# A change to a kernel

A Trainium2 kernel in Tile. Each change is traced through the code before it is run; then its result is given, and at the end why.

## The inputs

From the reference program:

~~~python
D_MODEL = 1024
BATCH = 1
SEQ = 512
DEPTH = 1
CHUNK = 64
Q_BLOCK = 128
DA_HEADS = 4
DA_HEAD_DIM = 64
DA_WIDTH = DA_HEADS * 2 * DA_HEAD_DIM
SB_HEADS = 8
SB_HEAD_DIM = 64
SB_WIDTH = SB_HEADS * SB_HEAD_DIM
MIX_WIDTH = DA_WIDTH + SB_WIDTH
IN_WIDTH = 3 * DA_WIDTH + 3 * SB_WIDTH
REL_BUCKETS = 32
REL_MAX_DIST = 128
N_GROUPS = 4
EXPERTS_PER_GROUP = 8
N_EXPERTS = N_GROUPS * EXPERTS_PER_GROUP
TOP_K = 2
EXPERT_HIDDEN = 512
MOE_BLOCK = 256
EPS = 1e-6
kernel_name = "hymba_diff_stickbreak_hmoe_block"
_drawn_inputs = setup_inputs
def setup_inputs(seed: int = 0) -> dict:
    key = jax.random.key(seed)
    ks = jax.random.split(key, 24)
    f32 = jnp.float32
    nrm = lambda k, shape, s: jax.random.normal(k, shape, f32) * s
    gain = lambda k, shape: 1.0 + 0.02 * jax.random.normal(k, shape, f32)
    return {
        "x": jax.random.normal(ks[0], (BATCH, SEQ, D_MODEL), f32),
        "g_attn": gain(ks[1], (DEPTH, D_MODEL)),
        "w_in": nrm(ks[2], (DEPTH, D_MODEL, IN_WIDTH), D_MODEL ** -0.5),
        "qn_g": gain(ks[3], (DEPTH, DA_HEAD_DIM)),
        "kn_g": gain(ks[4], (DEPTH, DA_HEAD_DIM)),
        "lam_q1": nrm(ks[5], (DEPTH, DA_HEAD_DIM), 0.1),
        "lam_k1": nrm(ks[6], (DEPTH, DA_HEAD_DIM), 0.1),
        "lam_q2": nrm(ks[7], (DEPTH, DA_HEAD_DIM), 0.1),
        "lam_k2": nrm(ks[8], (DEPTH, DA_HEAD_DIM), 0.1),
        "subln_g": gain(ks[9], (DEPTH, 2 * DA_HEAD_DIM)),
        "sb_out_g": gain(ks[10], (DEPTH, SB_HEAD_DIM)),
        "rel_bias": nrm(ks[11], (REL_BUCKETS, DA_HEADS), 0.5),
        "w_o": nrm(ks[12], (DEPTH, MIX_WIDTH, D_MODEL), MIX_WIDTH ** -0.5),
        "g_ffn": gain(ks[13], (DEPTH, D_MODEL)),
        "w_router_g": nrm(ks[14], (DEPTH, D_MODEL, N_GROUPS), D_MODEL ** -0.5),
        "b_router_g": nrm(ks[15], (DEPTH, N_GROUPS), 0.01),
        "w_router_e": nrm(ks[16], (DEPTH, D_MODEL, N_EXPERTS), D_MODEL ** -0.5),
        "b_router_e": nrm(ks[17], (DEPTH, N_EXPERTS), 0.01),
        "w1": nrm(ks[18], (DEPTH, N_EXPERTS, D_MODEL, EXPERT_HIDDEN), D_MODEL ** -0.5),
        "w3": nrm(ks[19], (DEPTH, N_EXPERTS, D_MODEL, EXPERT_HIDDEN), D_MODEL ** -0.5),
        "w2": nrm(ks[20], (DEPTH, N_EXPERTS, EXPERT_HIDDEN, D_MODEL), EXPERT_HIDDEN ** -0.5),
    }
def setup_inputs(seed=0):
    import zlib
    import numpy as np
    out = dict(_drawn_inputs(seed))
    spreads = {}
    factors = {'qn_g': 2.784,
     'kn_g': 3.315,
     'lam_q1': 64.0,
     'subln_g': 10.544,
     'sb_out_g': 8.513,
     'b_router_g': 64.0,
     'b_router_e': 29.975,
     'g_ffn': 5.13}
    for name, (base, spread) in spreads.items():
        noise = np.random.default_rng([zlib.crc32(name.encode()), seed]).standard_normal(out[name].shape)
        drawn = base * np.exp(spread * noise) if base else spread * noise
        out[name] = __import__('jax').numpy.asarray(drawn.astype(out[name].dtype))
    for name, factor in factors.items():
        out[name] = (out[name] * factor).astype(out[name].dtype)
    return out
~~~

## The kernel

This version passes the check below. Parts that the changes do not touch are left out, as marked.

~~~python
from contextlib import ExitStack
import numpy as np
import concourse.bass as bass
import concourse.tile as tile
from concourse import mybir
from concourse._compat import with_exitstack
F32 = mybir.dt.float32
F32R = mybir.dt.float32r
BF16 = mybir.dt.bfloat16
I32 = mybir.dt.int32
U32 = mybir.dt.uint32
AF = mybir.ActivationFunctionType
ALU = mybir.AluOpType
AX = mybir.AxisListType
PSUM = bass.MemoryType.PSUM
DRAM = bass.MemoryType.DRAM
P = 128
SEQ = 512
D = 1024
NT = SEQ // P
KC = D // P
NE = 32
HID = 512
# ... lines 24 to 30 stand in the diff
    def add(self, gen):
        self.gens.append(gen)
    def later(self, n, fn):
        self.due.append((self.tick + n, fn))
# ... lines 35 to 39 left out
    def step(self):
        self.tick += 1
        now = sorted((d for d in self.due if d[0] <= self.tick), key=lambda d: d[0])
        self.due = [d for d in self.due if d[0] > self.tick]
        for _, fn in now:
            fn()
        while self.gens:
            try:
                next(self.gens[0])
                return True
            except StopIteration:
                self.gens.pop(0)
        return False
    def fill(self, n):
        for _ in range(n):
            self.step()
    def flush(self):
        while self.due:
            now, self.due = sorted(self.due, key=lambda d: d[0]), []
            for _, fn in now:
                fn()
@with_exitstack
def tile_block(ctx: ExitStack, tc: tile.TileContext, a: dict, out: bass.AP):
    nc = tc.nc
    const = ctx.enter_context(tc.tile_pool(name="const", bufs=1, side="left"))
    dram = ctx.enter_context(tc.tile_pool(name="dram", bufs=1, space=DRAM))
    psum = ctx.enter_context(tc.tile_pool(name="psum", bufs=2, space=PSUM))
# ... lines 67 to 72 stand in the diff
    mixh = pool_mx.tile([P, NT, KC, P], F32R, name="mixh")
    mixl = pool_mx.tile([P, NT, KC, P], F32R, name="mixl")
    pool_mx.seal()
    pool_ht = tc.alloc_tile_pool(name="ht", bufs=1, side="right", reuse_waits="tile")
    ctx.enter_context(tc.manual_schedule())
    wv = Weave()
    x_in = a["x"][0].rearrange("(t p) d -> t p d", p=P)
# ... lines 80 to 86 stand in the diff
        x_t += [xt2[:, 0], xt2[:, 1]]
    g_tile = quad("kl", F32).rearrange("p a b c -> p a (b c)")
    g_all = g_tile[:, 0]
    r_tile = quad("kl", F32).rearrange("p a b c -> p a (b c)")
    oh_rel, vneg = r_tile[0:32, 0, 0:640], r_tile[0:4, 1, 0:640]
    COLS = {}
    for j in range(2):
# ... lines 94 to 129 stand in the diff
    ones_f = const.tile([P, P], F32, name="ones_f")
    nc.vector.memset(ones_f, 1.0)
    nc.gpsimd.affine_select(ident, ones_f, pattern=[[1, P]], compare_op=ALU.is_equal, fill=0.0,
                            base=0, channel_multiplier=-1)
    neg_half = const.tile([P, 8], F32, name="neg_half")
    nc.gpsimd.memset(neg_half, -0.5)
    def rstd_of(dst, ss, n, w):
        nc.vector.tensor_scalar(ss, ss, 1.0 / n, EPS, op0=ALU.mult, op1=ALU.add)
        nc.gpsimd.tensor_tensor(dst, ss, neg_half[:, :w], op=ALU.pow)
    hTh = pool_ht.tile([P, NT, KC, P], F32R, name="hTh")
    hTl = pool_ht.tile([P, NT, KC, P], F32R, name="hTl")
    sqs = [quad("kh", F32).rearrange("p a b c -> p a (b c)") for _ in range(2)]
    sqs = [sqs[t // 2][:, t % 2] for t in range(NT)]
    rs0 = const.tile([P, NT], F32, name="rs0")
    def square(t):
        ss = const.tile([P, 1], F32, tag="ss1", name="ss1", bufs=2)
        nc.scalar.activation(sqs[t], x_t[t], AF.Square, accum_out=ss)
        rstd_of(rs0[:, t:t + 1], ss, D, 1)
    def scale(t):
        for h in range(2):
            cs = slice(h * 512, h * 512 + 512)
            nc.vector.scalar_tensor_tensor(sqs[t][:, cs], x_t[t][:, cs], rs0[:, t:t + 1], g_all[:, cs],
                                           op0=ALU.mult, op1=ALU.mult)
    def turn_x(t, *between):
        for h in range(2):
            pb = bank("tr")
            for k in range(4):
                c = (4 * h + k) * P
                nc.tensor.transpose(pb[:, k * P:(k + 1) * P], sqs[t][:, c:c + P], ident)
            ph = pb.rearrange("p (k t) -> p k t", k=4)
            dh = hTh[:, t, 4 * h:4 * h + 4]
            nc.scalar.copy(dh, ph)
            for f in between[h:h + 1]:
# ... lines 163 to 168 stand in the diff
    high[0](), high[1](), low[0]()
    scale(0)
    square(1)
    low[1]()
    turn_x(0, high[2], high[3])
# ... lines 174 to 212 stand in the diff
        for f in todo or []:
            f()
    def rows_bundles(lh, ll, w, t0, pb, order, first_k=True, last_k=True):
        wh, wl = w
        for u in range(2):
            for n, k in enumerate(order):
                st, sp = first_k and n + u == 0, last_k and n == len(order) - 1 and u == 1
                for x, y, first, last in ((ll, wh, st, False), (lh, wl, False, False), (lh, wh, False, sp)):
                    nc.tensor.matmul(pb[:, u], lhsT=x[:, t0 + u, k], rhs=y[:, k], start=first, stop=last,
                                     skip_group_check=True)
                if n % 2 == 1:
                    yield
    def cols_bundles(w, c, pb):
        wh, wl = w
        cs = slice(c * P, (c + 1) * P)
        for k in range(KC):
            nc.tensor.matmul(pb, lhsT=wl[:, k, cs], rhs=hTh[:, :, k], start=(k == 0), stop=False)
            nc.tensor.matmul(pb, lhsT=wh[:, k, cs], rhs=hTl[:, :, k], start=False, stop=False)
            nc.tensor.matmul(pb, lhsT=wh[:, k, cs], rhs=hTh[:, :, k], start=False, stop=(k == KC - 1))
# ... lines 232 to 236 left out
    def put_q(qs, src, gain=None):
# ... lines 238 to 241 left out
        def low():
            for e in range(2):
                hi, lo = halves(e)
                nc.vector.scalar_tensor_tensor(qs(lo, e), src(hi), g[e], qs(hi, e).bitcast(F32), op0=ALU.mult,
                                               op1=ALU.subtract)
        wv.chain((1, low))
    def put_k(kh, kl, src, gain=None):
# ... lines 249 to 252 left out
        def low():
            for e in range(2):
                hi, lo = halves(e)
                nc.vector.scalar_tensor_tensor(kl(hi, e), src(hi), g[e], kh(hi, e).bitcast(F32), op0=ALU.mult,
                                               op1=ALU.subtract)
# ... lines 258 to 266 left out
        for t0 in (0, 2):
# ... lines 268 to 270 left out
    def make_sb(i, n, res):
# ... lines 272 to 275 left out
        for c in range(2):
            pb = bank("mm")
            yield from cols_bundles(split[i], c, pb)
            src = lambda rows, pb=pb: pb[rows]
# ... lines 280 to 284 left out
    def make_da(i, n, res):
# ... lines 286 to 289 left out
        for t0 in (0, 2):
# ... lines 291 to 302 left out
            def turn(t0=t0, sq=sq):
# ... lines 304 to 309 left out
                src = lambda rows: pt[rows]
                if n == "q":
                    put_q(lambda r, e: res["q"][r, e, :, cs], src, gqk[:, 0:1])
                else:
                    put_k(lambda r, e: res["k"][0][r, e, :, cs], lambda r, e: res["k"][1][r, e, :, cs], src,
                          gqk[:, 1:2])
            wv.chain((1, total), (4, norm), (3, turn))
    def mix_out(*parts):
        for dh, dl, pb, gain in parts:
            nc.scalar.activation(dh, pb, AF.Copy, scale=gain)
        def low():
            for dh, dl, pb, gain in parts:
                nc.vector.scalar_tensor_tensor(dl, pb, gain, dh.bitcast(F32), op0=ALU.mult, op1=ALU.subtract)
        wv.chain((1, low))
    def scores(r, c, e, i):
        n = (i + 1) * P
        kh, kl = r["k"]
        q = r["q"][:, e, c, i * P:(i + 1) * P]
        pb = bank("sc")
# ... lines 329 to 340 stand in the diff
        ss = const.tile([P, 8], F32, tag="ho", name="ho", bufs=2)[:, :groups]
        rs = const.tile([P, 8], F32, tag="hr", name="hr", bufs=2)[:, :groups]
        nc.scalar.activation(sq, src, AF.Square)
        def total():
            nc.vector.reduce_sum(ss, sq, axis=AX.X)
            rstd_of(rs, ss, width, groups)
# ... lines 347 to 360 stand in the diff
            nc.gpsimd.affine_select(nsig[:, i * P:n], nsig[:, i * P:n], pattern=[[-1, P]],
                                    compare_op=ALU.is_gt, fill=1.0, base=0, channel_multiplier=1)
            nc.gpsimd.affine_select(sig[:, i * P:n], sig[:, i * P:n], pattern=[[-1, P]],
                                    compare_op=ALU.is_gt, fill=0.0, base=0, channel_multiplier=1)
            rev = nsig[:, n::-1]
            nc.vector.tensor_tensor_scan(rev, rev, ones_f[:, 0:1].to_broadcast([P, n + 1]), 1.0,
                                         op0=ALU.mult, op1=ALU.mult)
# ... lines 368 to 374 stand in the diff
                for u in range(2):
# ... lines 376 to 382 stand in the diff
                    for t in range(NT):
                        nc.tensor.transpose(pb[:, t * P:(t + 1) * P],
                                            o[:, 2 * t:2 * t + 2].rearrange("p e d -> p (e d)"), ident)
# ... lines 386 to 400 stand in the diff
        lp = const.tile([P, 64], F32, name="lam_p")
        for i in range(2):
            nc.vector.scalar_tensor_tensor(lp, lamv[:, 2 * i], 1.0, lamv[:, 2 * i + 1], op0=ALU.mult,
                                           op1=ALU.mult, accum_out=s2[:, i:i + 1])
# ... lines 405 to 412 stand in the diff
            mn = const.tile([P, 2], F32, tag="mn", name="mn", bufs=4)
            sm = const.tile([P, 2], F32, tag="sm", name="sm", bufs=4)
            rc = const.tile([P, 2], F32, tag="rc", name="rc", bufs=4)
            cf = const.tile([P, 1], F32, tag="cf", name="cf", bufs=4)
# ... lines 417 to 423 stand in the diff
                nc.scalar.activation(e[:, :n], e[:, :n], AF.Exp, bias=mn[:, m:m + 1], scale=-1.0,
                                     accum_out=sm[:, m:m + 1])
                p.append(e)
            ps[i, h] = (p, sm, rc, cf)
        def combine(i, h):
            n = (i + 1) * P
            p, sm, rc, cf = ps[i, h]
            nc.vector.reciprocal(rc, sm)
            nc.vector.scalar_tensor_tensor(cf, sm[:, 0:1], neg_lam, rc[:, 1:2], op0=ALU.mult, op1=ALU.mult)
# ... lines 433 to 439 stand in the diff
                outs[i // 2] = pool_at.tile([P, 2, 2, P], F32, tag="on", name="on", bufs=2)
            po, o = pos[i // 2][:, h, i % 2], outs[i // 2][:, h, i % 2]
            w = ws.pop((i, h))
# ... lines 443 to 445 left out
            nc.scalar.activation(o, po, AF.Copy, scale=ps.pop((i, h))[2][:, 0:1])
            if i % 2 == 1 and h == 1:
                o4 = outs[i // 2].rearrange("p h u d -> p (h u) d")
                sq = pool.tile([P, 4, P], F32, tag="osq", name="osq", bufs=1)
                def turn():
                    pb = bank("tr", (P, 2, 2, P))
                    for hh in range(2):
                        for u in range(2):
                            nc.tensor.transpose(pb[:, hh, u], o4[:, 2 * hh + u], ident)
                    ts_ = slice(i - 1, i + 1)
# ... lines 456 to 534 stand in the diff
    def load_parts(p):
        keys = [(n, h, e) for n in ("w1", "w3", "w2") for h in range(2) for e in range(2)]
        t = {}
        for n, h, e in keys:
            t[n, h, e] = ring_tile()
            if n != "w2":
                nc.sync.dma_start(t[n, h, e], (w1 if n == "w1" else w3)[2 * p + e, h])
            else:
                src = w2c if p == NP - 1 else w2
                nc.sync.dma_start(t[n, h, e].rearrange("p (j d) -> p j d", j=4 if p == NP - 1 else 2),
# ... lines 545 to 555 stand in the diff
    gf_bc = h2t
    gf = a["g_ffn"]
    nc.sync.dma_start(gf_bc, bass.AP(tensor=gf.tensor, offset=gf.offset, ap=[[0, P], [1, D]]))
    wr = pool_r.tile([P, KC, 36], F32, name="wr")
    rbias = pool_r.tile([P, 36], F32, name="rbias")
    raw_r = {}
    for n, c0, w in (("w_router_g", 0, 4), ("w_router_e", 4, 32)):
        raw_r[n] = pool_r.tile([P, 2, 4 * w], F32, name=f"raw_{n}")
# ... lines 564 to 597 stand in the diff
    rstd2 = pool_r.tile([P, NT], F32, name="rstd2")
    sq2 = pool_r.tile([P, 512], F32, name="sq2")
    def half_done(t, h):
        xh = xs[:, t, h * 512:(h + 1) * 512]
        nc.scalar.activation(sq2, xh, AF.Square, accum_out=ssq[:, t, h:h + 1])
        pb = bank("tr")
        xp = xh.rearrange("p (b r) -> p r b", r=4)
        for r in range(4):
            nc.tensor.transpose(pb[:, r * P:(r + 1) * P], xp[:, r], ident)
        x2T[2 * t + h] = pool_raw.tile([P, 4, P], F32, tag="w_raw", name="x2T", bufs=4)
        nc.scalar.copy(x2T[2 * t + h], pb.rearrange("p (k t) -> p k t", k=4))
    def norm_done(t):
        ss = const.tile([P, 1], F32, tag="ss1", name="ss1", bufs=2)
        nc.vector.tensor_tensor(ss, ssq[:, t, 0:1], ssq[:, t, 1:2], op=ALU.add)
        rstd_of(rstd2[:, t:t + 1], ss, D, 1)
    def logits(t):
        pl = bank("sc", (P, 36))
        for k in range(KC):
            nc.tensor.matmul(pl, lhsT=x2T[2 * t + k // 4][:, k % 4], rhs=wr[:, k], start=(k == 0), stop=(k == KC - 1))
        nc.vector.scalar_tensor_tensor(lg[:, t], pl, rstd2[:, t:t + 1], rbias, op0=ALU.mult, op1=ALU.add)
    def make_h2(t, eng):
        hs = h2t.rearrange("p (h c) -> p h c", h=2)
        for h in range(2):
            nc.vector.scalar_tensor_tensor(
                hs[:, h].rearrange("p (r b) -> p r b", r=4),
                xs[:, t, h * 512:(h + 1) * 512].rearrange("p (b r) -> p r b", r=4),
                rstd2[:, t:t + 1], gf_all[:, h], op0=ALU.mult, op1=ALU.mult)
        for h in range(2):
# ... lines 626 to 654 stand in the diff
    desc = tmp([P, 4], "desc")
    nc.gpsimd.iota(desc, pattern=[[-1, 4]], base=4, channel_multiplier=0, allow_small_or_imprecise_dtypes=True)
# ... lines 657 to 660 left out
    before = tmp([P, P], "before", BF16)
    nc.gpsimd.affine_select(before, ones_f, pattern=[[1, P]], compare_op=ALU.is_gt, fill=0.0,
# ... lines 663 to 670 left out
    nc.vector.tensor_tensor(ge, lgg, gmb, op=ALU.subtract)
# ... lines 672 to 716 left out
    def dispatch(oh, gt):
# ... lines 718 to 738 left out
        def finish():
# ... lines 740 to 749 left out
            for e in range(2):
                rows = slice(64 * e, 64 * e + 64)
# ... lines 752 to 774 left out
        pb = bank("tr", (P, 4, P))
# ... lines 776 to 781 left out
        nc.scalar.activation(yh, py, AF.Copy, scale=gsl)
        nc.vector.scalar_tensor_tensor(yl, py, gsl, yh.bitcast(F32), op0=ALU.mult, op1=ALU.subtract)
# ... lines 784 to 786 left out
        py = [bank("sc") for _ in range(2)]
# ... lines 788 to 800 left out
    def combine_half(y, oht, c, store=False):
        yh, yl = y
        for t_ in range(NT):
# ... lines 804 to 806 left out
            acc = xs[:, t_, c * 512:(c + 1) * 512]
# ... lines 808 to 816 left out
    nc.vector.tensor_tensor(e2[:, :, 0], m8[:, :, 1], m8[:, :, 0], op=ALU.subtract)
    nc.scalar.activation(e2[:, :, 0], e2[:, :, 0], AF.Exp)
    nc.vector.scalar_tensor_tensor(den, e2[:, :, 0], 1.0, gs, op0=ALU.add, op1=ALU.mult)
    nc.vector.reciprocal(den, den)
    nc.vector.tensor_tensor(e2[:, :, 1], e2[:, :, 0], den, op=ALU.mult)
    nc.vector.tensor_tensor(a12[:, 0], a12[:, 0], den.unsqueeze(2).to_broadcast([P, NT, NE]), op=ALU.mult)
    nc.vector.tensor_tensor(a12[:, 1], a12[:, 1], e2[:, :, 1:2].to_broadcast([P, NT, NE]), op=ALU.mult)
    nc.vector.tensor_tensor(gate, a12[:, 0], a12[:, 1], op=ALU.add)
# ... lines 825 to 827 left out
    nc.vector.tensor_scalar(cint, cmax, -1.0, None, op0=ALU.add)
# ... lines 829 to 831 left out
    nc.vector.tensor_tensor(gate_hl[:, :, :, 1], gate, gate_hl[:, :, :, 0].bitcast(F32), op=ALU.subtract)
    turner = small([P, NT, P + 4], "turner", F32R)
    nc.vector.tensor_copy(turner[:, :, :P], ident.unsqueeze(1).to_broadcast([P, NT, P]))
    pool_r.release()
    pool_raw.release()
    work = tc.alloc_tile_pool(name="work", bufs=1, side="left", reuse_waits="tile")
    def overflow():
        n = len(slots)
        turn = [0]
        def spare():
            turn[0] += 1
            return slot_tile(ring[0] + (turn[0] - 1) % (n - 12))
        with tc.If(rounds > 0):
            with tc.For_i(0, rounds, 1):
                nc.vector.tensor_scalar(rank, rank, -float(SLOTS), None, op0=ALU.add)
                with tc.For_i(0, NP, 1) as iv:
                    rk, gt = wk("ork", [P, NT, 2]), wk("ogt", [P, NT, 2, 2])
                    nc.vector.tensor_copy(rk, rank[:, :, bass.ds(iv * 2, 2)])
                    nc.vector.tensor_copy(gt, gate_hl[:, :, bass.ds(iv * 2, 2)].bitcast(F32))
# ... lines 851 to 854 left out
                    def fetch(n, h, e):
                        t[n, h, e] = spare()
                        if n == "w2":
                            nc.sync.dma_start(t[n, h, e].rearrange("p (j d) -> p j d", j=2),
                                              w2[bass.ds(iv * 2 + e, 1), h].rearrange("o p j d -> p (o j) d"))
                        else:
                            src = w1 if n == "w1" else w3
                            nc.sync.dma_start(t[n, h, e],
                                              src[bass.ds(iv * 2 + e, 1), h].rearrange("o p f -> p (o f)"))
# ... lines 864 to 883 left out
    for p in range(NP):
# ... lines 885 to 895 left out
        else:
            for nxt in ahead if p == 0 else load_parts(p + 1):
                pass
        sl = hidden(tiles, d)
        nd = None if p >= NP - 2 else pair_dispatch(p + 1)
        g = nd["gather"]() if nd else iter(())
        run(*([combine_half(prev[0], prev[1], 0)] if prev else []), (next(g) for _ in range(4 if nd else 0)))
# ... lines 903 to 906 left out
        if not last:
            prev = outputs(tiles, ht, d["gsl"]), d["oht"]
            tiles, d = nxt, nd
    yh, yl = new_y()
    for c in range(2):
        py = bank("sc")
        for j in range(4):
            for e in range(2):
                nc.tensor.matmul(py[64 * e:64 * e + 64], lhsT=ht[:, j, 64 * e:64 * e + 64],
# ... lines 916 to 925 stand in the diff
           (1, 17), (2, 18), (3, 19), (4, 20), (5, 21), (6, 22), (7, 23), (8, 24), (12, 25), (16, 26),
           (23, 27), (32, 28), (46, 29), (64, 30), (91, 31)]
def rel_onehot():
    rel = np.arange(-511, 129)
    oh = np.zeros((32, 640), np.float32)
    for i, (s, b) in enumerate(_STARTS):
# ... lines 932 to 934 left out
_INS = ['x', 'g_attn', 'w_in', 'qn_g', 'kn_g', 'lam_q1', 'lam_k1', 'lam_q2', 'lam_k2', 'subln_g',
        'sb_out_g', 'rel_bias', 'w_o', 'g_ffn', 'w_router_g', 'b_router_g', 'w_router_e', 'b_router_e',
        'w1', 'w3', 'w2']
def kernel(**inputs):
    import concourse.bacc as bacc
    from concourse.bass_utils import run_bass_kernel_spmd
# ... lines 941 to 952 left out
~~~

## The check

Each version is built for the chip and then run in the instruction-level simulator with its race detector on. The run must end, and the outputs must be finite and agree with the reference within bounds. A version can fail by a data race, a semaphore race, a deadlock, NaN or inf, wrong values, a read of memory that it has not written, or a refusal by the build. The simulator fills memory that was never written with NaN and refuses most reads of bytes that still belong to an earlier tile. Tile gives a tile its slot at its first write; tiles of one tag take their slots in the order in which the code first writes them, while other ready work may be reordered; a deadlock over slots is found when the kernel is built.

## Change 1, to the kernel above

~~~diff
--- before.py
+++ after.py
@@ -24,7 +24,6 @@
 SLOTS = 64
 EPS = 1e-6
 BIG = 1e30
-N_E1 = 12
 class Weave:
     def __init__(self):
         self.gens, self.due, self.tick = [], [], 0
@@ -67,6 +66,7 @@
     def bank(tag, shape=(P, 512), name=None):
         return psum.tile(list(shape), F32, tag=tag, name=name or f"ps_{tag}")
     pool_w8 = tc.alloc_tile_pool(name="w8", bufs=1, side="left", reuse_waits="tile")
+    pool_q8 = tc.alloc_tile_pool(name="q8", bufs=1, side="left", reuse_waits="tile")
     pool_raw = tc.alloc_tile_pool(name="raw", bufs=1, side="left", reuse_waits="tile")
     pool_at = tc.alloc_tile_pool(name="at", bufs=1, side="left", reuse_waits="tile")
     pool_mx = tc.alloc_tile_pool(name="mx", bufs=1, side="right", reuse_waits="tile")
@@ -80,7 +80,7 @@
     w_in = a["w_in"][0].rearrange("(k p) c -> p k c", p=P)
     w_o = a["w_o"][0].rearrange("(k p) c -> p k c", p=P)
     def quad(tag, dt=F32R):
-        return pool_at.tile([P, 2, 2, SEQ], dt, tag=tag, name=tag, bufs=2)
+        return pool_q8.tile([P, 2, 2, SEQ], dt, tag=tag, name=tag, bufs=2)
     x_t = []
     for _ in range(2):
         xt2 = quad("qs", F32).rearrange("p a b c -> p a (b c)")
@@ -94,36 +94,51 @@
         for i, n in enumerate(("q", "k", "v")):
             COLS["da", n, j] = 512 * i + 256 * j
             COLS["sb", n, j] = 1536 + 512 * i + 256 * j
-    ORDER = [("sb", "v", 0), ("sb", "q", 0), ("sb", "k", 0), ("sb", "q", 1), ("sb", "k", 1), ("sb", "v", 1),
-             ("da", "q", 0), ("da", "k", 0), ("da", "v", 0), ("da", "q", 1), ("da", "k", 1), ("da", "v", 1)]
-    SRC = [(w_in, COLS[c]) for c in ORDER] + [(w_o, 256 * c) for c in range(4)]
+    ORDER = [(g, n, j) for g in ("da", "sb") for j in range(2) for n in ("q", "k", "v")]
+    N_IN = len(ORDER)
+    KF = 6
+    PIECES = [(i, w_in[:, k:k + 2, COLS[c]:COLS[c] + 256], k // 2) for i, c in enumerate(ORDER)
+              for k in range(0, KC, 2)]
+    PIECES += [(N_IN + c, w_o[:, k:k + 2, 256 * c:256 * c + 256], k // 2) for c in range(4) for k in range(0, KF, 2)]
+    PIECES += [(N_IN + 4, w_o[:, KF:, 256 * c:256 * c + 256], c) for c in range(4)]
     raw, split = {}, {}
-    def load_w(i, k):
-        if i < len(SRC):
-            src, c0 = SRC[i]
-            raw[i, k] = pool_raw.tile([P, 2, 256], F32, tag="w_raw", name="w_raw", bufs=4)
-            nc.sync.dma_start(raw[i, k], src[:, k:k + 2, c0:c0 + 256])
+    def load_w():
+        if len(raw) < len(PIECES):
+            i, src, n = PIECES[len(raw)]
+            raw[i, n] = pool_raw.tile([P, 2, 256], F32, tag="w_raw", name="w_raw", bufs=4)
+            nc.sync.dma_start(raw[i, n], src)
     def split_pieces(i, eng):
-        if i >= len(SRC):
-            return []
-        wh = pool_w8.tile([P, KC, 256], F32R, tag="w_h", name="w_h", bufs=2)
-        wl = pool_w8.tile([P, KC, 256], F32R, tag="w_l", name="w_l", bufs=2)
+        wh = pool_w8.tile([P, 2048], F32R, tag="w_h", name="w_h", bufs=2)
+        wl = pool_w8.tile([P, 2048], F32R, tag="w_l", name="w_l", bufs=2)
+        if i == N_IN + 4:
+            wh, wl = (w.rearrange("p (k c) -> p k c", k=2) for w in (wh, wl))
+            part = lambda w, n: w[:, :, 256 * n:256 * n + 256]
+        else:
+            wh, wl = (w.rearrange("p (k c) -> p k c", c=256) for w in (wh, wl))
+            part = lambda w, n: w[:, 2 * n:2 * n + 2]
         split[i] = (wh, wl)
-        def high(k):
-            nc.scalar.copy(wh[:, k:k + 2], raw[i, k])
-        def low(k):
-            e = eng(k) if callable(eng) else eng
-            e.tensor_tensor(wl[:, k:k + 2], raw[i, k], wh[:, k:k + 2].bitcast(F32), op=ALU.subtract)
-            load_w(i + 1, k)
-        return [lambda f=f, k=k: f(k) for k in range(0, KC, 2) for f in (high, low)]
+        def high(n):
+            nc.scalar.copy(part(wh, n), raw[i, n])
+        def low(n):
+            eng.tensor_tensor(part(wl, n), raw[i, n], part(wh, n).bitcast(F32), op=ALU.subtract)
+            load_w()
+        return [lambda f=f, n=n: f(n) for j, _, n in PIECES if j == i for f in (high, low)]
     nc.sync.dma_start(x_t[0], x_in[0])
     ga = a["g_attn"]
     nc.scalar.dma_start(g_all, bass.AP(tensor=ga.tensor, offset=ga.offset, ap=[[0, P], [1, D]]))
-    load_w(0, 0)
-    load_w(0, 2)
+    gqk = const.tile([P, 2], F32, name="gqk")
+    gsub = const.tile([P, 1], F32, name="gsub")
+    gsb = const.tile([P, 1], F32, name="gsb")
+    col = lambda ap, n: bass.AP(tensor=ap.tensor, offset=ap.offset, ap=[[1, n], [1, 1]])
+    for m in range(2):
+        rows = slice(64 * m, 64 * m + 64)
+        nc.scalar.dma_start(gqk[rows, 0:1], col(a["qn_g"], 64))
+        nc.scalar.dma_start(gqk[rows, 1:2], col(a["kn_g"], 64))
+    load_w()
+    load_w()
     nc.sync.dma_start(x_t[1], x_in[1])
-    load_w(0, 4)
-    load_w(0, 6)
+    load_w()
+    load_w()
     for t in range(2, NT):
         nc.sync.dma_start(x_t[t], x_in[t])
     ident = const.tile([P, P], F32, name="ident")
@@ -163,6 +178,7 @@
                 f()
             nc.vector.tensor_tensor(hTl[:, t, 4 * h:4 * h + 4], ph, dh.bitcast(F32),
                                     op=ALU.subtract)
+    nc.gpsimd.tensor_scalar(gqk[:, 0:1], gqk[:, 0:1], -0.125, None, op0=ALU.mult)
     first = split_pieces(0, nc.gpsimd)
     high, low = first[0::2], first[1::2]
     square(0)
@@ -174,39 +190,31 @@
     low[2](), low[3]()
     scale(1)
     square(2)
-    gqk = const.tile([P, 2], F32, name="gqk")
-    gsub = const.tile([P, 1], F32, name="gsub")
-    gsb = const.tile([P, 1], F32, name="gsb")
     lamv = pool_at.tile([P, 4, 64], F32, name="lamv")
     rb = pool_at.tile([32, 4], F32, name="rb")
-    bt = pool_at.tile([P, 4, 512], F32, name="bt")
+    bt = pool_q8.tile([P, 4, 512], F32, tag="bt", name="bt")
     vdram = dram.tile([4, P, 640], F32, name="vdram")
-    col = lambda ap, n: bass.AP(tensor=ap.tensor, offset=ap.offset, ap=[[1, n], [1, 1]])
     def small_loads():
         nc.sync.dma_start(rb, a["rel_bias"])
         nc.sync.dma_start(oh_rel, a["rel_onehot"])
         for m in range(2):
-            rows = slice(64 * m, 64 * m + 64)
-            nc.sync.dma_start(gsb[rows], col(a["sb_out_g"], 64))
-            nc.sync.dma_start(gqk[rows, 0:1], col(a["qn_g"], 64))
-            nc.sync.dma_start(gqk[rows, 1:2], col(a["kn_g"], 64))
+            nc.sync.dma_start(gsb[64 * m:64 * m + 64], col(a["sb_out_g"], 64))
         nc.sync.dma_start(gsub, col(a["subln_g"], 128))
         for i, n in enumerate(("lam_q1", "lam_k1", "lam_q2", "lam_k2")):
             s = a[n]
             nc.sync.dma_start(lamv[:, i], bass.AP(tensor=s.tensor, offset=s.offset, ap=[[0, P], [1, 64]]))
     def bias_rows():
-        nc.vector.tensor_scalar(gqk[:, 0:1], gqk[:, 0:1], -0.125, None, op0=ALU.mult)
         nc.vector.tensor_scalar(gsub, gsub, 0.8, None, op0=ALU.mult)
         for c0, c1 in ((0, 512), (512, 640)):
             pb = bank("o")
             nc.tensor.matmul(pb[:4, :c1 - c0], lhsT=rb, rhs=oh_rel[:, c0:c1], start=True, stop=True)
             nc.scalar.mul(vneg[:, c0:c1], pb[:4, :c1 - c0], -1.0)
         nc.sync.dma_start(vdram, vneg.unsqueeze(1).to_broadcast([4, P, 640]))
-    def with_split(i, bundles, eng=None, at=(5, 6, 7, 8, 9, 10, 11, 12)):
+    def with_split(i, bundles, at=(5, 6, 7, 8, 9, 10, 11, 12)):
         todo = None
         for n, b in enumerate(bundles):
             if n == at[0]:
-                todo = split_pieces(i + 1, eng or nc.vector)
+                todo = split_pieces(i + 1, nc.vector)
             if n in at and todo:
                 todo.pop(0)()
             yield b
@@ -329,12 +337,12 @@
         nc.tensor.matmul(pb[:, :n], lhsT=q, rhs=kl[:, e, c, :n], start=True, stop=False)
         nc.tensor.matmul(pb[:, :n], lhsT=q, rhs=kh[:, e, c, :n], start=False, stop=True)
         return pb
-    def transposed(src, i, pool, tag, bufs):
+    def transposed(src, i, pool):
         n = (i + 1) * P
         pb = bank("tr")
         for j in range(i + 1):
             nc.tensor.transpose(pb[:, j * P:(j + 1) * P], src[:, j * P:(j + 1) * P], ident)
-        dst = pool.tile([P, NT, P], F32, tag=tag, name=tag, bufs=bufs)
+        dst = pool.tile([P, NT, P], F32, tag="pT", name="pT", bufs=3)
         nc.scalar.copy(dst[:, :i + 1], pb[:, :n].rearrange("p (j t) -> p j t", t=P))
         return dst
     def head_norm(o, src, sq, groups, width, after):
@@ -347,14 +355,12 @@
         def norm():
             nc.vector.tensor_tensor(o, src, rs.unsqueeze(2).to_broadcast([P, groups, width]), op=ALU.mult)
         wv.chain((1, total), (4, norm), (3, after))
-    def sb_attention(pool, j, r, per_step):
-        tasks = [(c, i, e) for c in range(2) for i in range(NT) for e in range(2)]
+    def sb_tasks(pool, j, r, rows):
         sigs, ats, pos = {}, {}, {}
         def weights(c, i, e):
             n = (i + 1) * P
             z = scores(r, c, e, i)
-            sig = pool.tile([P, SEQ], F32, tag="sig", name="sig", bufs=3)
-            nsig = pool.tile([P, SEQ + 1], F32, tag="nsig", name="nsig", bufs=3)
+            sig, nsig = (pool.tile([P, SEQ + 1], F32, tag="p", name="p", bufs=8) for _ in range(2))
             nc.scalar.activation(nsig[:, :n], z[:, :n], AF.Sigmoid, scale=-0.125)
             nc.scalar.activation(sig[:, :n], z[:, :n], AF.Sigmoid, scale=0.125)
             nc.gpsimd.memset(nsig[:, n:n + 1], 1.0)
@@ -368,7 +374,7 @@
             nc.gpsimd.tensor_tensor(sig[:, :n], sig[:, :n], nsig[:, 1:n + 1], op=ALU.mult)
             sigs[c, i, e] = sig
         def values(c, i, e):
-            if (i, e) == (0, 0):
+            if (i, e) == (rows[c][0], 0):
                 pos[c] = bank("o", (P, NT, 2, 64))
             at = ats.pop((c, i, e))
             for s in range(i + 1):
@@ -376,7 +382,7 @@
                     nc.tensor.matmul(pos[c][64 * u:64 * u + 64, i, e], lhsT=at[:, s, 64 * u:64 * u + 64],
                                      rhs=r["v"][:, s, P * c + 64 * e:P * c + 64 * e + 64], start=(s == 0),
                                      stop=(s == i))
-            if (i, e) == (NT - 1, 1):
+            if (i, e) == (rows[c][-1], 1):
                 o = pool_at.tile([P, 8, 64], F32, tag="on", name="on", bufs=2)
                 def turn():
                     pb = bank("tr")
@@ -386,15 +392,9 @@
                     ck = 4 + 2 * j + c
                     mix_out((mixh[:, :, ck], mixl[:, :, ck], pb.rearrange("p (t q) -> p t q", q=P), gsb))
                 head_norm(o, pos[c].rearrange("p t e d -> p (t e) d"), o, 8, 64, turn)
-        for n in range(len(tasks) + 3):
-            if 0 <= n - 2 < len(tasks):
-                k = tasks[n - 2]
-                ats[k] = transposed(sigs.pop(k), k[1], pool, "aT", 3)
-            if n < len(tasks):
-                weights(*tasks[n])
-            if n >= 3:
-                values(*tasks[n - 3])
-            wv.fill(per_step(n))
+        def turn_w(c, i, e):
+            ats[c, i, e] = transposed(sigs.pop((c, i, e)), i, pool)
+        return [(weights, None, turn_w, values, (c, i, e)) for c in range(2) for i in rows[c] for e in range(2)]
     neg_lam = const.tile([P, 1], F32, name="neg_lam")
     def make_lambda():
         s2 = const.tile([P, 2], F32, name="lam_s")
@@ -405,8 +405,7 @@
         nc.scalar.activation(s2, s2, AF.Exp)
         nc.vector.tensor_tensor(neg_lam, s2[:, 1:2], s2[:, 0:1], op=ALU.subtract)
         nc.vector.tensor_scalar(neg_lam, neg_lam, -0.2, None, op0=ALU.add)
-    def da_attention(pool, j, r, per_step, bt):
-        tasks = [(i, h) for i in range(NT) for h in range(2)]
+    def da_tasks(pool, j, r):
         ps, ws, rcs, pos, outs = {}, {}, {}, {}, {}
         def weights(i, h):
             n = (i + 1) * P
@@ -417,7 +416,7 @@
             p = []
             for m in range(2):
                 z = scores(r, h, m, i)
-                e = pool.tile([P, SEQ], F32, tag="p", name="p", bufs=6)
+                e = pool.tile([P, SEQ + 1], F32, tag="p", name="p", bufs=8)
                 nc.vector.tensor_tensor_reduce(e[:, :n], z[:, :n], bt[:, 2 * j + h, 384 - i * P:512],
                                                scale=1.0, scalar=3e38, op0=ALU.add, op1=ALU.min,
                                                accum_out=mn[:, m:m + 1])
@@ -433,7 +432,7 @@
             nc.vector.scalar_tensor_tensor(p[0][:, :n], p[1][:, :n], cf, p[0][:, :n], op0=ALU.mult,
                                            op1=ALU.add)
         def turn_w(i, h):
-            ws[i, h] = transposed(ps[i, h][0][0], i, pool, "wT", 3)
+            ws[i, h] = transposed(ps[i, h][0][0], i, pool)
         def values(i, h):
             if i % 2 == 0 and h == 0:
                 pos[i // 2] = bank("o", (P, 2, 2, P))
@@ -456,79 +455,40 @@
                     mix_out(*((mixh[:, ts_, 2 * j + hh], mixl[:, ts_, 2 * j + hh], pb[:, hh], gsub)
                               for hh in range(2)))
                 head_norm(o4, o4, sq, 4, P, turn)
-        for n in range(len(tasks) + 3):
-            if 0 <= n - 2 < len(tasks):
-                turn_w(*tasks[n - 2])
+        return [(weights, combine, turn_w, values, (i, h)) for i in range(NT) for h in range(2)]
+    def attention(tasks, fills, lag):
+        for n in range(len(tasks) + 4):
+            for m in range(n):
+                if m < len(tasks) and m + lag(m) == n:
+                    tasks[m][2](*tasks[m][4])
             if n < len(tasks):
-                weights(*tasks[n])
-            if n >= 3:
-                values(*tasks[n - 3])
-            k = per_step(n)
+                tasks[n][0](*tasks[n][4])
+            for m in range(n):
+                if m < len(tasks) and m + lag(m) + 1 == n:
+                    tasks[m][3](*tasks[m][4])
+            k = fills(n)
             wv.fill(k // 2)
-            if 0 <= n - 1 < len(tasks):
-                combine(*tasks[n - 1])
+            if 0 <= n - 1 < len(tasks) and tasks[n - 1][1]:
+                tasks[n - 1][1](*tasks[n - 1][4])
             wv.fill(k - k // 2)
     res = {(g, j): {} for g in ("sb", "da") for j in range(2)}
     for i, (g, n, j) in enumerate(ORDER):
         r = res[g, j]
         gen = make_v(i, r) if n == "v" else (make_sb(i, n, r) if g == "sb" else make_da(i, n, r))
         wv.add(with_split(i, gen))
-    pool_w = tc.alloc_tile_pool(name="sbw", bufs=1, side="left", reuse_waits="tile")
-    small_loads()
-    wv.fill(2)
-    turn_x(1)
-    scale(2)
-    square(3)
-    wv.fill(4)
-    turn_x(2)
-    scale(3)
-    wv.fill(4)
-    turn_x(3)
-    wv.fill(14)
-    bias_rows()
-    wv.fill(8)
-    nc.sync.dma_start(bt, bass.AP(tensor=vdram.tensor, offset=vdram.offset + 127,
-                                    ap=[[639, P], [640 * P, 4], [1, 512]]))
-    nc.vector.memset(bt[0:64, :, 448:512], BIG)
-    wv.fill(17)
-    sb_attention(pool_w, 0, res["sb", 0], lambda n: 3 if n < 16 else 0)
-    sb_attention(pool_w, 1, res["sb", 1], lambda n: 3 if n < 16 else 0)
-    pool_w.release()
-    pool_w = tc.alloc_tile_pool(name="daw", bufs=1, side="left", reuse_waits="tile")
-    make_lambda()
-    wv.fill(2)
-    da_attention(pool_w, 0, res["da", 0], lambda n: 4, bt)
-    KFIRST, KLAST = (4, 5, 6, 7, 0, 1), (2, 3)
-    part0 = {}
-    def out_start():
-        for t0 in (0, 2):
-            part0[t0] = bank("mm", (P, 2, 256))
-            yield from rows_bundles(mixh, mixl, split[12], t0, part0[t0], KFIRST, last_k=False)
-    wv.add(with_split(12, out_start(), at=(2, 3, 4, 5, 6, 7, 8, 9)))
-    wv.fill(8)
-    da_attention(pool_w, 1, res["da", 1], lambda n: 2, bt)
-    wv.flush()
-    while wv.step():
-        pass
-    pool_ht.release()
-    h2h = mixh.rearrange("p t (h r) q -> p t h (r q)", h=2)
-    h2l = mixl.rearrange("p t (h r) q -> p t h (r q)", h=2)
-    pool_xs = tc.alloc_tile_pool(name="xs", bufs=1, side="right", reuse_waits="tile")
-    xs = pool_xs.tile([P, NT, D], F32, name="xs")
-    pool_xs.seal()
-    for t in range(NT):
-        nc.sync.dma_start(xs[:, t], x_in[t])
-    pool_w.release()
-    pool_at.release()
     w1 = a["w1"][0].rearrange("e (h p r) f -> e h p (r f)", h=2, p=P)
     w3 = a["w3"][0].rearrange("e (h p r) f -> e h p (r f)", h=2, p=P)
     w2 = a["w2"][0].rearrange("e (h j p) d -> e h p j d", h=2, p=P)
     w2c = a["w2"][0].rearrange("e (j p) (c d) -> e c p j d", p=P, c=2)
     NP = NE // 2
-    slots, ring = [], [0]
+    pools = {"w8": pool_w8, "q8": pool_q8}
+    slots, ring = [("xs", "e0", 1), ("xs", "e1", 1), ("q8", "bt", 1)], [0]
+    slots += [("q8", tag, 2) for tag in ("qs", "kl", "kh", "qs", "kl", "kh")]
+    slots += [("n", f"n{i}", 1) for i in range(3)]
+    slots += [("w8", tag, 2) for tag in ("w_h", "w_l", "w_h", "w_l")]
     def slot_tile(i):
         pool, tag, bufs = slots[i % len(slots)]
-        return pool.tile([P, 2048], F32, tag=tag, name=tag, bufs=bufs)
+        return pools[pool].tile([P, 2048], F32, tag=tag, name=tag, bufs=bufs)
     def ring_tile():
         ring[0] += 1
         return slot_tile(ring[0] - 1)
@@ -545,11 +505,67 @@
                                   src[2 * p + e, h])
             yield t
         yield t
+    loads = load_parts(0)
+    x_tile = []
+    def open_x():
+        pool_ht.release()
+        pools["xs"] = tc.alloc_tile_pool(name="xs", bufs=1, side="right", reuse_waits="tile")
+        xs = pools["xs"].tile([P, NT, D], F32, name="xs")
+        for t in range(NT):
+            nc.sync.dma_start(xs[:, t], x_in[t])
+        x_tile.append(xs)
+        next(loads), next(loads)
+        pools["xs"].seal()
+    def add_x(t0, nt, c0, pb):
+        w = 512 // nt
+        acc = x_tile[0][:, t0:t0 + nt, c0:c0 + w]
+        nc.vector.tensor_tensor(acc, pb, acc, op=ALU.add)
+    def out_first(c):
+        if c == 0:
+            open_x()
+        for t0 in (0, 2):
+            pb = bank("mm", (P, 2, 256))
+            yield from rows_bundles(mixh, mixl, split[N_IN + c], t0, pb, range(KF))
+            add_x(t0, 2, 256 * c, pb)
+    for c in range(4):
+        wv.add(with_split(N_IN + c, out_first(c), at=(2, 3, 4, 5, 6, 7, 8, 9)))
+    pool_w = tc.alloc_tile_pool(name="pw", bufs=1, side="left", reuse_waits="tile")
+    small_loads()
+    wv.fill(2)
+    turn_x(1)
+    scale(2)
+    square(3)
+    wv.fill(4)
+    turn_x(2)
+    scale(3)
+    wv.fill(4)
+    turn_x(3)
+    wv.fill(8)
+    bias_rows()
+    wv.fill(8)
+    nc.sync.dma_start(bt, bass.AP(tensor=vdram.tensor, offset=vdram.offset + 127,
+                                    ap=[[639, P], [640 * P, 4], [1, 512]]))
+    wv.fill(20)
+    nc.vector.memset(bt[0:64, :, 448:512], BIG)
+    make_lambda()
+    wv.fill(2)
+    up, down = tuple(range(NT)), tuple(reversed(range(NT)))
+    tasks = (da_tasks(pool_w, 0, res["da", 0]) + da_tasks(pool_w, 1, res["da", 1])
+             + sb_tasks(pool_w, 0, res["sb", 0], (up, up)) + sb_tasks(pool_w, 1, res["sb", 1], (up, down)))
+    attention(tasks, lambda n: 6 if n < 16 else 2 + n % 2 if n < 48 else 2, lambda n: 2 if n < 32 else 3)
+    while wv.step():
+        pass
+    wv.flush()
+    xs = x_tile[0]
+    h2h = mixh.rearrange("p t (h r) q -> p t h (r q)", h=2)
+    h2l = mixl.rearrange("p t (h r) q -> p t h (r q)", h=2)
+    pool_w.release()
+    pool_at.release()
     pool_r = tc.alloc_tile_pool(name="rt", bufs=1, side="left", reuse_waits="tile")
-    pool_e1 = tc.alloc_tile_pool(name="experts1", bufs=1, side="right", reuse_waits="tile")
-    slots += [(pool_e1, f"e{i}", 1) for i in range(N_E1)]
-    slots += [(pool_w8, tag, 2) for tag in ("w_h", "w_l", "w_h", "w_l")]
-    loads = load_parts(0)
+    pools["n"] = tc.alloc_tile_pool(name="experts", bufs=1, side="right", reuse_waits="tile")
+    for tiles in loads:
+        pass
+    pools["n"].seal()
     gfp = pool_r.tile([P, 2, 4], F32, name="gfp")
     nc.sync.dma_start(gfp, a["g_ffn"][0].rearrange("(h p r) -> p h r", h=2, p=P))
     h2t = pool_r.tile([P, D], F32, name="h2t")
@@ -564,34 +580,12 @@
         nc.sync.dma_start(raw_r[n], a[n][0].rearrange("(h p r) c -> p h (r c)", h=2, p=P))
     for s, c0, n in ((a["b_router_g"], 0, 4), (a["b_router_e"], 4, 32)):
         nc.sync.dma_start(rbias[:, c0:c0 + n], bass.AP(tensor=s.tensor, offset=s.offset, ap=[[0, P], [1, n]]))
-    def add_x(t0, nt, c0, pb):
-        acc = xs[:, t0:t0 + nt, c0:c0 + 512 // nt]
-        nc.vector.tensor_tensor(acc, pb, acc, op=ALU.add)
-    for t0 in (0, 2):
-        for _ in rows_bundles(mixh, mixl, split[12], t0, part0[t0], KLAST, first_k=False):
-            pass
-        add_x(t0, 2, 0, part0[t0])
     gf_all = pool_r.tile([P, 2, 4, P], F32, name="gf_all")
-    pieces = []
-    for c in (1,):
-        for t0 in (0, 2):
-            pb = bank("mm", (P, 2, 256))
-            for n, _ in enumerate(rows_bundles(mixh, mixl, split[13], t0, pb, range(KC))):
-                if t0 == 0 and n == 1:
-                    next(loads), next(loads)
-                    pieces = split_pieces(14, nc.vector)
-                if pieces:
-                    pieces.pop(0)()
-            add_x(t0, 2, 256, pb)
     nc.gpsimd.tensor_copy(gf_all, gf_bc.rearrange("p (h b r) -> p h r b", h=2, r=4))
     for n, c0, w in (("w_router_g", 0, 4), ("w_router_e", 4, 32)):
         nc.vector.tensor_tensor(wr[:, :, c0:c0 + w], raw_r[n].rearrange("p h (r c) -> p (h r) c", r=4),
                                 gfp.rearrange("p h r -> p (h r)").unsqueeze(2).to_broadcast([P, KC, w]),
                                 op=ALU.mult)
-    for _ in range(N_E1 - 2):
-        tiles = next(loads)
-    for f in split_pieces(15, nc.vector):
-        f()
     x2T = {}
     lg = pool_r.tile([P, NT, 36], F32, name="lg")
     ssq = pool_r.tile([P, NT, 2], F32, name="ssq")
@@ -626,29 +620,27 @@
             nc.scalar.copy(h2h[:, t, h], hs[:, h])
         for h in range(2):
             eng.tensor_tensor(h2l[:, t, h], hs[:, h], h2h[:, t, h].bitcast(F32), op=ALU.subtract)
+    def out_last(t):
+        wh, wl = split[N_IN + 4]
+        for h in range(2):
+            pb = bank("mm")
+            for k in range(2):
+                for x, y in ((mixl, wh), (mixh, wl), (mixh, wh)):
+                    nc.tensor.matmul(pb, lhsT=x[:, t, KF + k], rhs=y[:, k, 512 * h:512 * h + 512],
+                                     start=(k == 0 and x is mixl), stop=(k == 1 and x is mixh and y is wh))
+            add_x(t, 1, 512 * h, pb)
     for t in range(NT):
-        pb = bank("mm", (P, 2, 256))
-        for u in range(2):
-            wh, wl = split[14 + u]
-            for k in range(KC):
-                nc.tensor.matmul(pb[:, u], lhsT=mixl[:, t, k], rhs=wh[:, k], start=(k == 0), stop=False)
-                nc.tensor.matmul(pb[:, u], lhsT=mixh[:, t, k], rhs=wl[:, k], start=False, stop=False)
-                nc.tensor.matmul(pb[:, u], lhsT=mixh[:, t, k], rhs=wh[:, k], start=False, stop=(k == KC - 1))
-                if (u, k) == (0, 3):
-                    half_done(t, 0)
-                if t > 0:
-                    if (u, k) == (0, 5):
-                        half_done(t - 1, 1)
-                        norm_done(t - 1)
-                    if (u, k) == (1, 4):
-                        logits(t - 1)
-                        make_h2(t - 1, nc.gpsimd)
-        add_x(t, 1, 512, pb.rearrange("p u c -> p (u c)"))
-    half_done(NT - 1, 1)
+        out_last(t)
+        if t > 0:
+            half_done(t - 1, 0), half_done(t - 1, 1)
+            norm_done(t - 1)
+            logits(t - 1)
+            make_h2(t - 1, nc.gpsimd)
+    half_done(NT - 1, 0), half_done(NT - 1, 1)
     norm_done(NT - 1)
     logits(NT - 1)
     ahead = load_parts(1)
-    for _ in range(len(slots) - N_E1):
+    for _ in range(4):
         next(ahead)
     small = lambda shape, name, dt=F32: const.tile(list(shape), dt, name=name)
     tmp = lambda shape, name, dt=F32: pool_r.tile(list(shape), dt, name=name)
@@ -916,10 +908,11 @@
                                  rhs=tiles["w2", c, e][:, j * 512:(j + 1) * 512], start=(j == 0), stop=(j == 3))
         put_y(yh[:, c], yl[:, c], py, d["gsl"])
         run(combine_half((yh, yl), d["oht"], c, store=True))
-    pool_e1.release()
-    pool_xs.release()
+    pools["n"].release()
+    pools["xs"].release()
     pool_mx.release()
     work.release()
+    pool_q8.release()
     pool_w8.release()
 _STARTS = [(-511, 15), (-90, 14), (-63, 13), (-45, 12), (-31, 11), (-22, 10), (-15, 9), (-11, 8),
            (-7, 7), (-6, 6), (-5, 5), (-4, 4), (-3, 3), (-2, 2), (-1, 1), (0, 0),
~~~

### Trace

1. The diff in order.
 - `N_E1` is removed. A left pool `q8` is added, holding `quad` tags `qs`, `kl`, `kh` (2 x 8 KiB each) and `bt` (8 KiB).
 - `ORDER` now puts all of "da" before "sb". `KF = 6`. `PIECES` has 12*4 + 4*3 + 4 = 64 entries. `load_w` and `split_pieces` are rewritten.
 - The `gqk` loads move to the scalar queue, and its scaling moves to gpsimd.
 - `transposed` uses one tag, `pT`. `sig` and `nsig` share tag `p` with the da weights (8 bufs of 513).
 - The attentions become task lists run by one `attention` with `fills` and `lag`.
 - `out_first(c)` (k 0..5 of w_o) joins the weave. `open_x` opens `xs` there, and `out_last` does k 6, 7.
 - The expert ring `slots` is relisted over xs, q8, n and w8. The releases at the end follow.

2. Raw pieces. Four `load_w()` calls run up front, and each `low(n)` ends in `load_w()`, so piece m+4 is requested after piece m is consumed. With 4 `w_raw` bufs, piece 0 uses slot 0 and piece 4 reuses it after `low(0)`. The last, piece 63, is requested by piece 59. Keys `(i, n)` are unique, including `(N_IN + 4, c)`. This is sound.

3. Split shapes. For i = 16, `[P, 2048]` viewed with k=2 gives `[P, 2, 1024]`, and `w[:, :, 256*n:...]` matches raw `[P, 2, 256]`. Out items have 2*2*3 = 12 bundles. `at` runs 2..9, which covers 8 closures for item 15 and 6 for items 12 to 14. All closures are issued.

4. `gqk`. Both halves of both columns are DMAed before the gpsimd scaling, and the first reader is `turn` of da q. It is written before it is read, and both operands are in SBUF.

5. Slot reuse in `q8`. The `qs` slots first hold x and then da0 and da1 q. The `kl` slots hold `g_tile` and `r_tile`, then da0 and da1 k. `scale(3)` and `bias_rows` are emitted before the new writers. `bt` is DMAed after `vdram`, and its memset follows the DMA on the same tile.

6. Tag `p`: two tiles per task, 8 bufs. At iteration n the turn of n-2 (or n-3) is emitted before `weights(n)`, so at most 3 tasks hold 6 tiles. Does writing `nsig` before `sig` matter? The two have equal size, and slots go by first write, so the order is harmless.

7. PSUM. `rows = (3,2,1,0)` allocates `pos[c]` at `rows[c][0]` and finishes at `rows[c][-1]`. Each (i, e) group runs start to stop before the next starts, so clearing the bank's bits costs no sum: the data stays.

8. The "tr" banks. Turns of `make_da` for da1 fall at ticks 65, 73, 81 and 89 (16 bundles per item, 8 ticks of chain). The first da head turn is at tick 92. At most one bank is held over a tick, and the second serves `transposed`.

9. Ticks before attention: 2+4+4+8+8+20+2 = 48, which is three items of 16 bundles. `rows_bundles` yields 2*4 per t0, so 16 for an item with two t0. The yield in `cols_bundles` is on an omitted line. The `at` list up to 12 needs at least 13 bundles, and one yield per k gives 16.

10. Are the inputs ready for each attention? da0 k finishes about tick 41, before n=0 at 48. da1 k finishes at about 90, before n=8 at 96. sb0 q and k finish by about 130, before n=16 at 144. sb1 k finishes at about 178, before n=32 at 184, and its v by 193, before the values that need it. All are ready.

11. When do `out_first` reads of `mixh[:, t, 0..5]` happen? The twelve input items use 192 ticks, so item 12 starts at tick 193. `order` is `range(KF)` and a yield comes at odd n. So tick 193 issues k 0, 1; tick 194 issues k 2, 3; tick 195 issues k 4, 5, all for t=0.

12. Who writes channels 4 and 5? `ck = 4 + 2 * j + c`, so sb0 c=0 writes 4 and c=1 writes 5. These are written for all t at once, by `mix_out((mixh[:, :, ck], ...))`. c=0's last task is m=23, whose values are at n=26, tick 144+25 = 169. The chain (1, 4, 3) puts its turn at 177 and the low part at 178, both before 195.

13. c=1's last task is m=31. `lag(31)` is 2, so values run at n=34. The tick at the start of n=34 is 48 + 96 + nine 2s + nine 3s = 189. `head_norm` then chains total at 190, norm at 194 and turn at 197, with `low` at 198. The chain's body is omitted, but steps of 1, 4, 3 run in that order only as relative delays.

14. So in program order the matmuls of tick 195 take `mixl[:, 0, 5]` and `mixh[:, 0, 5]` as `lhsT` two ticks before the ScalarE copy writes `mixh[:, :, 5]`, and three before VectorE writes `mixl[:, :, 5]`. Is there an earlier writer of channel 5? da writes only `2 * j + hh`, 0 to 3, and sb1 writes 6 and 7. `mixh` and `mixl` are the first tiles of the right-hand pool, so no earlier data is there.

15. Could Tile delay the read? It derives dependencies from the access history. A read issued before the write gets no edge from it, and the write merely waits for the read. Nothing in `out_first` waits for the chain, and `flush` comes at the very end. The bytes read are never-written ones. The order is fixed by the Python trace, so it holds on every schedule.

16. The slack: an omitted extra yield of two or three ticks over twelve items would close the gap. The printed numbers 48, 96 and 144 fit exactly 16 per item.

17. The remaining places. `open_x` frees `ht` after the last input matmul, and xs (16 KiB) plus e0 and e1 (16 KiB) take the 32 KiB of `hTh` and `hTl`. `load_parts(0)` needs 12 tiles: 2 + 1 + 6 + 3. `load_parts(1)` takes the 4 w8 slots after `out_last`. `make_h2(t-1)` overwrites `mixh[:, t-1]` only after `out_last(t-1)` has read it. These hold.

18. One fault stands: `out_first(0)` reads channel 5 of `mixh` and `mixl` before any write. It is met as a read of unwritten memory. The doubt left is the omitted yield and chain lines. The forecast is a failure by an unwritten read.

Verdict before the run: it reads memory that it has not written, or goes out of bounds (chance of passing: 30 in 100).

### Result

The version deadlocked.

~~~text
DeadlockException: Deadlock detected!
Tile qs_6542 (needed by I-6442, BassTileConditionalBlock from kernel.py::836) is waiting for a slot of tag 'qs' (without tag= or offset=, a tile's tag is its name) of pool 'q8' (bufs=2); only 1 of that tag's slots is held (by qs_6291), but this control-flow block can't start until as many are free as its body uses.
If the tiles on a line above must be live at the same time, raise bufs= for their tag or give some of them another tag.
  line 942, in kernel: with tile.TileContext(nc) as tc:
~~~

## Trying a fix

The block cannot start until as many `qs` slots are free as its body uses; one of two is held by `qs_6291`. Sixteen parts of 12 tiles bring `ring[0]` to 192, index 0 of the 16 `slots`. `spare()` therefore cycles over indices 0 to 3: `e0`, `e1`, `bt`, `qs`. Twelve fetches likely write `qs` three times, so the body wants both slots. The last part, still live, holds indices 4 to 15, including the second `qs` at 6. The relisted `slots` set this off; the spares must be tags of one buffer, so `n0` moves to index 3. The build stopped before the simulator could meet steps 13 to 18: tick 195 reads channel 5, written at 197 and 198. Four ticks fewer in `fills` bring those writes to 193 and 194.

~~~diff
--- before.py
+++ after.py
@@ -483,7 +483,7 @@
     NP = NE // 2
     pools = {"w8": pool_w8, "q8": pool_q8}
-    slots, ring = [("xs", "e0", 1), ("xs", "e1", 1), ("q8", "bt", 1)], [0]
+    slots, ring = [("xs", "e0", 1), ("xs", "e1", 1), ("q8", "bt", 1), ("n", "n0", 1)], [0]
     slots += [("q8", tag, 2) for tag in ("qs", "kl", "kh", "qs", "kl", "kh")]
-    slots += [("n", f"n{i}", 1) for i in range(3)]
+    slots += [("n", f"n{i}", 1) for i in range(1, 3)]
     slots += [("w8", tag, 2) for tag in ("w_h", "w_l", "w_h", "w_l")]
     def slot_tile(i):
@@ -553,5 +553,5 @@
     tasks = (da_tasks(pool_w, 0, res["da", 0]) + da_tasks(pool_w, 1, res["da", 1])
              + sb_tasks(pool_w, 0, res["sb", 0], (up, up)) + sb_tasks(pool_w, 1, res["sb", 1], (up, down)))
-    attention(tasks, lambda n: 6 if n < 16 else 2 + n % 2 if n < 48 else 2, lambda n: 2 if n < 32 else 3)
+    attention(tasks, lambda n: 6 if n < 16 else 2 + n % 2 if 23 < n < 48 else 2, lambda n: 2 if n < 32 else 3)
     while wv.step():
         pass
~~~

The four spares become `e0`, `e1`, `bt` and `n0`, none shared with the last part, while the ring keeps 16 slots and its first two in `xs`. The second channel write now precedes its read by one tick. The new risk is starting sb1 early: `n=32` falls at tick 180 against its first keys at 170, and `n=36` at 190 against its first values at 185. Left-out yields or chain delays could upset that margin, so a pass is likely rather than certain. Chance of passing: 77 in 100.

The patched version passed the check.

The run confirms that the patched version builds and passes the check; it was not run on a chip. The reordered ring cures the slot fault; the `fills` hunk gives up four weave steps before `n=34`. "must be tags of one buffer" is too strong: a two-buffer tag whose slots are both free would serve. The 192 and the live last part rest on the unprinted call of `overflow`, and the three writes of `qs` on the left-out calls of `fetch`. The two hunks were run only together, so the run does not show that the `fills` hunk was needed.

## Why change 1 failed

A control-flow block whose body takes only new tiles of a tag starts only when as many of that tag's slots are free as its body uses. The rule comes from the message. Before the change, ring positions 0 to 3 were `e0` to `e3`, one buffer each, so no spare shared a tag with a live tile.

The read of channel 5 has another rule. Tile orders a read only behind writes that the program issued before it, and the weave's ticks alone set that order here.

On a chip. The build stops while the instructions are being ordered, so no program exists and nothing reaches a chip.

The trace in hindsight. No step visited `overflow()`. Step 17 counted "2 + 1 + 6 + 3" and closed with "These hold"; the count is right for `load_parts(0)`, but it leaves out the ring's other user, `spare()`. The relisted `slots` and `% (n - 12)` were both printed.

Steps 11 to 15 named a second fault, which was not run: the build stopped earlier. If the chain's delays add up and every input item yields 16 times, their count stands.

The patched version's last hunk removes it on the same assumptions. Values for task 31 still come at n=34, now at tick 48 + 96 + 41 = 185, so the turn is at 193 and `low` at 194. Both precede the read at 195. Step 18 is false in "One fault stands" and in its forecast: the slot deadlock stands too, and it stops the build before any read.

To carry over. When a change relists a ring of slots so that positions share a multi-buffer tag, check every user of the ring: before a control-flow block whose body takes only new tiles of such a tag starts, it needs as many of that tag's slots free as its body uses, and a tile of that tag that is still live holds one of them.
